# A change to a kernel

A Trainium2 kernel in Tile. Each change is traced through the code before it is run; then its result is given, and at the end why.

## The inputs

From the reference program:

~~~python
D_MODEL = 1024
BATCH = 1
SEQ = 512
DEPTH = 1
CHUNK = 64
Q_BLOCK = 128
D_FF = 2816
FFN_RES_WEIGHT = 0.5
ADA_SUBLAYERS = 3
ADA_WIDTH = ADA_SUBLAYERS * 3 * D_MODEL
MLA_HEADS = 8
MLA_Q_RANK = 256
MLA_KV_RANK = 128
MLA_NOPE = 64
MLA_ROPE = 32
MLA_V = 64
ROPE_THETA = 10000.0
CA_HEADS = 8
CA_HEAD_DIM = 64
CA_LEFT_CHUNKS = 8
CA_BAND = CA_LEFT_CHUNKS + 1
MAX_REL_DIST = 256
CA_WIDTH = CA_HEADS * CA_HEAD_DIM
MLA_OUT_WIDTH = MLA_HEADS * MLA_V
W_IN_COLS = MLA_Q_RANK + MLA_KV_RANK + MLA_ROPE + 3 * CA_WIDTH + 2 * D_MODEL
EPS = 1e-6
NEG_INF = -1e30
kernel_name = "hybrid_mla_chunkattn_macaron_adaln"
_drawn_inputs = setup_inputs
def setup_inputs(seed: int = 0) -> dict:
    key = jax.random.key(seed)
    ks = jax.random.split(key, 24)
    L, D = DEPTH, D_MODEL
    def w(k, shape, fan_in, mult=1.0):
        return jax.random.normal(k, shape, jnp.float32) * (mult * fan_in ** -0.5)
    def gain(k, shape):
        return 1.0 + 0.1 * jax.random.normal(k, shape, jnp.float32)
    offsets = jax.random.randint(ks[2], (BATCH, 1), 0, 64, dtype=jnp.int32) * CHUNK
    positions = offsets + jnp.arange(SEQ, dtype=jnp.int32)[None, :]
    return {
        "x": jax.random.normal(ks[0], (BATCH, SEQ, D), jnp.float32),
        "c": jax.random.normal(ks[1], (BATCH, D), jnp.float32),
        "positions": positions,
        "w_ada": w(ks[3], (L, D, ADA_WIDTH), D),
        "b_ada": 0.1 * jax.random.normal(ks[4], (L, ADA_WIDTH), jnp.float32),
        "ffn1_norm": gain(ks[5], (L, D)),
        "ffn1_w_in": w(ks[6], (L, D, 2 * D_FF), D),
        "ffn1_w_out": w(ks[7], (L, D_FF, D), D_FF),
        "mix_norm": gain(ks[8], (L, D)),
        "w_in": w(ks[9], (L, D, W_IN_COLS), D),
        "mla_q_norm": gain(ks[10], (L, MLA_Q_RANK)),
        "mla_w_uq": w(ks[11], (L, MLA_Q_RANK, MLA_HEADS * (MLA_NOPE + MLA_ROPE)), MLA_Q_RANK),
        "mla_kv_norm": gain(ks[12], (L, MLA_KV_RANK)),
        "mla_w_ukv": w(ks[13], (L, MLA_KV_RANK, MLA_HEADS * (MLA_NOPE + MLA_V)), MLA_KV_RANK),
        "rel_bias": 0.5 * jax.random.normal(ks[14], (L, 2 * MAX_REL_DIST + 1, CA_HEADS), jnp.float32),
        "w_branch_a": w(ks[15], (L, MLA_OUT_WIDTH, D), MLA_OUT_WIDTH),
        "w_branch_b": w(ks[16], (L, CA_WIDTH, D), CA_WIDTH),
        "w_out": w(ks[17], (L, D, D), D),
        "ffn2_norm": gain(ks[18], (L, D)),
        "ffn2_w_in": w(ks[19], (L, D, 2 * D_FF), D),
        "ffn2_w_out": w(ks[20], (L, D_FF, D), D_FF),
        "final_norm": gain(ks[21], (D,)),
    }
def setup_inputs(seed=0):
    import zlib
    import numpy as np
    out = dict(_drawn_inputs(seed))
    spreads = {}
    factors = {'mix_norm': 2.803, 'mla_q_norm': 8.0, 'mla_kv_norm': 3.27}
    for name, (base, spread) in spreads.items():
        noise = np.random.default_rng([zlib.crc32(name.encode()), seed]).standard_normal(out[name].shape)
        drawn = base * np.exp(spread * noise) if base else spread * noise
        out[name] = __import__('jax').numpy.asarray(drawn.astype(out[name].dtype))
    for name, factor in factors.items():
        out[name] = (out[name] * factor).astype(out[name].dtype)
    return out
~~~

## The kernel

This version passes the check below. Parts that the changes do not touch are left out, as marked.

~~~python
import math
from contextlib import ExitStack
import numpy as np
import concourse.bass as bass
import concourse.tile as tile
from concourse import mybir
from concourse.masks import make_identity
F32 = mybir.dt.float32
F32R = mybir.dt.float32r
I32 = mybir.dt.int32
AF = mybir.ActivationFunctionType
ALU = mybir.AluOpType
AX = mybir.AxisListType
PSUM = bass.MemoryType.PSUM
P = 128
S = 512
D = 1024
NT = S // P
KT = D // P
FF = 2816
NF = FF // P
F0 = 3
HEADS = 8
NOPE, ROPE = 64, 32
QD = NOPE + ROPE
HROPE = ROPE // 2
LAT = 256 + 128 + 32
EPS = 1e-6
BIG = 1e30
MLA_SCALE = QD ** -0.5
CA_SCALE = 64 ** -0.5
COL_FFN1, COL_MIX, COL_FFN2, COL_Q, COL_KV, COL_C = 0, 8, 16, 24, 26, 27
COL_B = 35
EARLY = 2
GA = 5
MLA_PLAN = "f2 t0 f2 t1 s0 s1 f1 v0 s2 f1 t2 v1 f2 s3 t3 f1 v2 f1 v3"
TURN_PLAN = "f2 t0 f2 t1 s0 s1 f2 v0 s2 f2 t2 v1 f2 s3 t3 f2 v2 f2 v3"
CA_PLAN = "f2 t0 f2 t1 s0 s1 f2 s2 f2 v0 t2 f2 v1 s3 t3 f2 v2 f1 v3"
END_PLAN = "f3 t0 f2 t1 s0 s1 f2 v0 s2 f2 t2 v1 f2 s3 t3 f2 v2 f0 v3"
NCOL = COL_B + 72
def split_bits(value, bits, parts):
    out = []
    for _ in range(parts - 1):
        _, e = math.frexp(value)
        q = 2.0 ** (e - bits)
        piece = math.floor(value / q) * q
        out.append(piece)
        value -= piece
    out.append(float(np.float32(value)))
    return out
class Head:
    def __init__(self, blk, h, scores, mask, v, out):
        self.blk, self.nc, self.h, self.scores_into, self.mask, self.out = blk, blk.nc, h, scores, mask, out
        self.probs = blk.sc4((P, 10 * P))
        self.st = blk.stat()
        self.v = v
        self.offs = [P * (qi * (qi + 1) // 2) for qi in range(NT)]
        self.pts = {}
    def scores(self, qi):
        nc = self.nc
        n, o = (qi + 1) * P, self.offs[qi]
        s = self.blk.bank("s")
        self.scores_into(s, qi, n)
        p = self.probs[:, o:o + n]
        low, tot, inv = (self.st[:, 4 * qi + i:4 * qi + i + 1] for i in range(3))
        nc.vector.tensor_tensor_reduce(
            p, s[:, :n], self.mask[:, (NT - 1 - qi) * P:], 1.0, 3.0e38, ALU.add, ALU.min, low)
        nc.scalar.activation(p, p, AF.Exp, scale=-1.0, bias=low, accum_out=tot)
        nc.vector.reciprocal(inv, tot)
        nc.vector.tensor_scalar(p, p, inv, None, op0=ALU.mult)
    def turn(self, kb):
        nc = self.nc
        n = (NT - kb) * P
        pt = self.blk.bank("t")
        for i, qi in enumerate(range(kb, NT)):
            o = self.offs[qi] + kb * P
            nc.tensor.transpose(pt[:, i * P:(i + 1) * P], self.probs[:, o:o + P], self.blk.ident)
        pair = self.blk.slot([P, 2, 512], F32R, "pt")
        ph, pl = pair[:, 0], pair[:, 1]
        nc.scalar.copy(ph[:, :n], pt[:, :n])
        nc.vector.tensor_tensor(pl[:, :n], pt[:, :n], ph[:, :n].bitcast(F32), op=ALU.subtract)
        self.pts[kb] = ph, pl
    def values(self, kb):
        mm = self.nc.tensor.matmul
        if kb == 0:
            self.vs = self.blk.v_parts(self.v, self.h)
            self.o = self.blk.bank("o")
        n = (NT - kb) * P
        for i, part in enumerate(self.pts[kb]):
            mm(self.o[:, kb * P:], self.vs[:, kb], part[:, :n], start=kb == 0 and i == 0, stop=kb == NT - 1 and i == 1)
    def finish(self):
        nc, blk, h = self.nc, self.blk, self.h
        o32, b = blk.o32[:, h // 2 % 2], (h % 2) * 64
        main, rest = slice(b, b + 64), slice(64 - b, 128 - b)
        nc.scalar.copy(o32[main], self.o[rest])
        nc.vector.tensor_tensor(o32[main], self.o[main], o32[main], op=ALU.add)
        if h % 2:
            self.out.append(blk.slot([P, 2, S], F32R, "o_hl"))
            blk.split(o32, self.out[-1][:, 0], self.out[-1][:, 1])
class Fill:
    def __init__(self, ahead):
        self.jobs, self.ready, self.run, self.ahead = [], [], None, ahead
    def add(self, prepare, run):
        self.jobs.append((prepare, run))
    def look(self, n):
        while self.jobs and len(self.ready) < n:
            prepare, run = self.jobs.pop(0)
            self.ready.append((run, prepare()))
# ... lines 109 to 122 left out
    def drain(self):
        self(1 << 30)
class Block:
    def __init__(self, tc, io, ctx):
        self.tc, self.nc, self.io = tc, tc.nc, io
        nc = self.nc
        self.fix = ctx.enter_context(tc.tile_pool(name="fix", bufs=1))
        self.ring = ctx.enter_context(tc.tile_pool(name="ring", bufs=3))
        self.main = ctx.enter_context(tc.tile_pool(name="main", bufs=NF))
        self.ps = ctx.enter_context(tc.tile_pool(name="ps", bufs=2, space=PSUM))
        fix = self.fix
        self.x = fix.tile([P, NT, D], F32, tag="x16", name="x_sb")
        dram = ctx.enter_context(tc.tile_pool(name="dram", bufs=1, space=bass.MemoryType.DRAM))
        self.x_home = [dram.tile([P, D], F32, name=f"x_home{t}") for t in range(NT)]
        self.hH = fix.tile([P, KT, S], F32R, name="h_hi")
        self.hL = fix.tile([P, KT, S], F32R, name="h_lo")
        self.ident = fix.tile([P, P], F32, name="ident")
        self.ones = fix.tile([P, P], F32R, name="ones")
        self.cols = fix.tile([P, NCOL], F32, name="cols_sb")
        self.cact = fix.tile([P, KT], F32, name="cact")
        self.neghalf = fix.tile([P, 4], F32, name="neghalf")
        self.scale = [fix.tile([P, KT], F32, name=f"scale{i}") for i in range(3)]
        self.shift = [fix.tile([P, KT], F32, name=f"shift{i}") for i in range(3)]
        self.cos = fix.tile([P, NT, HROPE], F32, name="cos_sb")
        self.sin = fix.tile([P, NT, HROPE], F32, name="sin_sb")
        self.ss = fix.tile([P, NT, 2], F32, name="ss")
        self.rstd = fix.tile([P, NT], F32, name="rstd")
# ... lines 150 to 152 left out
    def bank(self, tag):
        return self.ps.tile([P, 512], F32, tag=tag, name="ps_" + tag, bufs={"mm": 3, "o": 1}.get(tag, 2))
    def slot(self, shape, dtype, name):
        return self.main.tile(list(shape), dtype, tag="slot", name=name, bufs=NF)
    def sc4(self, shape=(P, D), dtype=F32):
        return self.ring.tile(list(shape), dtype, tag="sc4", name="sc4")
    def raw(self, n, src):
        t = self.ring.tile([P, n], F32, tag="raw", name="raw", bufs=4)
        self.nc.sync.dma_start(t, src)
        return t
    def split(self, src, hi, lo, low_engine=None):
        nc = self.nc
        nc.scalar.copy(hi, src)
        (low_engine or nc.vector).tensor_tensor(lo, src, hi.bitcast(F32), op=ALU.subtract)
    def unit(self, n, src, low_engine=None, store=None):
        raw = self.raw(n, src)
        if store:
            hi, lo = (store([P, n], F32R, "w" + p) for p in "hl")
        else:
            hi = self.ring.tile([P, n], F32R, tag="wh", name="wh")
            lo = self.ring.tile([P, n], F32R, tag="wl", name="wl")
        self.split(raw, hi, lo, low_engine or self.low_engine)
        return hi, lo
    def mm3(self, ps, lhs, rhs, start, stop):
        (lh, ll), (rh, rl) = lhs, rhs
        mm = self.nc.tensor.matmul
        mm(ps, lh, rh, start=start, stop=False)
        mm(ps, lh, rl, start=False, stop=False)
        mm(ps, ll, rh, start=False, stop=stop)
    def rsqrt(self, out, mean):
        nc = self.nc
        n = mean.shape[-1]
        nc.gpsimd.tensor_tensor(out, mean, self.neghalf[:, :n], op=ALU.pow)
    def square_half(self, t, hf, junk):
        self.nc.scalar.activation(
            junk, self.x[:, t, hf * 512:(hf + 1) * 512], AF.Square,
            scale=1.0 / 32.0, accum_out=self.ss[:, t, hf:hf + 1])
    def token_rstd(self, t):
        nc = self.nc
        nc.vector.tensor_scalar(self.ss[:, t, 0:1], self.ss[:, t, 0:1], EPS, None, op0=ALU.add)
        nc.vector.tensor_tensor(self.ss[:, t, 0:1], self.ss[:, t, 0:1], self.ss[:, t, 1:2], op=ALU.add)
        self.rsqrt(self.rstd[:, t:t + 1], self.ss[:, t, 0:1])
    def norm_token(self, t, which, xn):
        nc = self.nc
        nc.vector.tensor_scalar(xn, self.x[:, t], self.rstd[:, t:t + 1], None, op0=ALU.mult)
        h32 = xn.rearrange("p (k c) -> p k c", k=KT)
        for g in range(2):
            pt = self.bank("t")
            for j in range(4):
                nc.tensor.transpose(pt[:, j * P:(j + 1) * P], xn[:, (4 * g + j) * P:(4 * g + j + 1) * P], self.ident)
            for j in range(4):
                k = 4 * g + j
                sc, sh = self.scale[which][:, k:k + 1], self.shift[which][:, k:k + 1]
                if j == 0:
                    nc.vector.tensor_scalar(h32[:, k], pt[:, j * P:(j + 1) * P], sc, sh, op0=ALU.mult, op1=ALU.add)
                else:
                    nc.scalar.activation(h32[:, k], pt[:, j * P:(j + 1) * P], AF.Identity, scale=sc, bias=sh)
        ts = slice(t * P, (t + 1) * P)
        self.split(h32, self.hH[:, :, ts], self.hL[:, :, ts])
    def ada_step(self, acc, j, w, first=False):
        if first:
            self.nc.vector.tensor_scalar(acc, w, self.cact[:, j:j + 1], None, op0=ALU.mult)
        else:
            self.nc.vector.scalar_tensor_tensor(acc, w, self.cact[:, j:j + 1], acc, op0=ALU.mult, op1=ALU.add)
    def ada_columns(self, acc, vec):
        nc = self.nc
        res = self.ring.tile([P, KT], F32, tag="adac", name="adac", bufs=2)
        for g in range(0, KT, 4):
            pt = self.bank("t")
            for j in range(4):
                nc.tensor.transpose(pt[:, j * P:(j + 1) * P], acc[:, (g + j) * P:(g + j + 1) * P], self.ident)
            nc.vector.tensor_reduce(res[:, g:g + 4], pt.rearrange("p (j c) -> p j c", j=4), axis=AX.X, op=ALU.add)
        b = COL_B + KT * vec
        nc.vector.tensor_tensor(res, res, self.cols[:, b:b + KT], op=ALU.add)
        return res
    def ada_rows(self, acc, out):
        nc = self.nc
        hi, lo = self.sc4(dtype=F32R), self.sc4(dtype=F32R)
        self.split(acc, hi, lo)
        for hf in range(2):
            cs = slice(hf * 512, (hf + 1) * 512)
            ps = self.bank("t")
            nc.tensor.matmul(ps, self.ones, hi[:, cs], start=True, stop=False)
            nc.tensor.matmul(ps, self.ones, lo[:, cs], start=False, stop=True)
            nc.scalar.mul(out[:, cs], ps, 0.5)
    def ada_vector(self, vec):
        io, nc = self.io, self.nc
        layer, kind = divmod(vec, 3)
        acc = self.main.tile([P, D], F32, tag="ada", name="ada_acc", bufs=1)
        if kind == 2:
            nc.gpsimd.memset(acc, 0.0)
            nc.scalar.dma_start(acc[0:1], io["b_ada"][:, vec * D:(vec + 1) * D])
        for j in range(KT):
            self.ada_step(acc, j, self.raw(D, io["w_ada"][j * P:(j + 1) * P, vec * D:(vec + 1) * D]), j == 0 and kind < 2)
            yield
        if kind == 2:
            self.gate[layer] = self.fix.tile([P, D], F32, tag="gate", name="gate_bc", bufs=2)
            self.ada_rows(acc, self.gate[layer])
        else:
            res = self.ada_columns(acc, vec)
            if kind == 0:
                nc.vector.tensor_copy(self.shift[layer], res)
            else:
                col = (COL_FFN1, COL_MIX, COL_FFN2)[layer]
                nc.vector.scalar_tensor_tensor(
                    self.scale[layer], res, 1.0, self.cols[:, col:col + KT], op0=ALU.add, op1=ALU.mult)
        yield
    def vectors(self, vecs):
        for vec in vecs:
            yield from self.ada_vector(vec)
    @staticmethod
    def advance(gen, n):
        for _ in range(n):
            next(gen, None)
    def rope_angles(self):
        nc, io = self.nc, self.io
        n = NT * HROPE
        work = self.sc4((P, 4, n))
        pos_i = self.ring.tile([P, NT], I32, tag="posi", name="pos_i", bufs=1)
        freq, pos = work[:, 3, :HROPE], work[:, 3, HROPE:HROPE + NT]
        nc.scalar.dma_start(pos_i, io["pos"])
        nc.scalar.dma_start(freq, io["freq"])
        nc.vector.tensor_copy(pos, pos_i)
        ang, q, r = (work[:, i] for i in range(3))
        for t in range(NT):
            nc.vector.tensor_scalar(ang[:, t * HROPE:(t + 1) * HROPE], freq, pos[:, t:t + 1], None, op0=ALU.mult)
        magic = 1.5 * 2.0 ** 23
        nc.vector.tensor_scalar(q, ang, 1.0 / (2.0 * math.pi), magic, op0=ALU.mult, op1=ALU.add)
        nc.vector.tensor_scalar(q, q, magic, None, op0=ALU.subtract)
        big = magic * 2.0 ** 11
        nc.vector.tensor_scalar(r, q, big, big, op0=ALU.add, op1=ALU.subtract)
        nc.vector.tensor_tensor(q, q, r, op=ALU.subtract)
        for piece in split_bits(2.0 * math.pi, 12, 4):
            for part in (r, q):
                nc.vector.scalar_tensor_tensor(ang, part, -piece, ang, op0=ALU.mult, op1=ALU.add)
        lim = 3.1415925
        nc.vector.tensor_scalar(ang, ang, lim, -lim, op0=ALU.min, op1=ALU.max)
        sin = self.sin.rearrange("p t f -> p (t f)")
        cos = self.cos.rearrange("p t f -> p (t f)")
        nc.scalar.activation(sin, ang, AF.Sin)
        nc.scalar.activation(q, ang, AF.Sin, scale=0.5)
        nc.vector.tensor_tensor(q, q, q, op=ALU.mult)
        nc.vector.tensor_scalar(cos, q, -2.0, 1.0, op0=ALU.mult, op1=ALU.add)
    def start(self):
        nc, io = self.nc, self.io
        nc.scalar.dma_start(self.cols, io["cols"])
        engines = {getattr(mybir.EngineType, e) for e in ("PE", "SP", "DVE", "Activation", "Pool")}
        with self.tc.manual_schedule(engines=engines):
            return self.first_units()
    def first_units(self):
        nc, io = self.nc, self.io
        ones = self.ones.bitcast(F32)[:, 0:1]
        gain, bsc = self.cols[:, COL_FFN1:COL_FFN1 + KT], self.cols[:, COL_B + KT:COL_B + 2 * KT]
        base = self.ring.tile([P, KT], F32, tag="adac", name="base", bufs=2)
        banks = [self.bank(tag) for tag in ("mm", "mm", "mm", "o", "s", "s")]
        turned = [self.slot([P, 2, S], F32, "xn_t") for _ in range(KT // 2)]
        xns = [self.slot([P, D], F32, "xn0") for _ in range(NT)]
        accs, raws, units, pts, pas = {}, {}, {}, {}, {}
        def load_ada(k):
            parts = []
            for g in range(2):
                parts.append(self.slot([P, D], F32, "w_first"))
                nc.sync.dma_start(parts[-1], io["w_first"][k, g])
            accs[k] = self.slot([P, 2 * P], F32, "ada0"), parts
        def load_w(k):
            raws[k] = self.raw(2 * F0 * P, io["w1_first"][k])
        def split_w(k):
            hi = self.ring.tile([P, 2 * F0 * P], F32R, tag="wh", name="wh")
            lo = self.ring.tile([P, 2 * F0 * P], F32R, tag="wl", name="wl")
            self.split(raws.pop(k), hi, lo, nc.gpsimd)
            units[k] = hi, lo
        def steps(k, js):
            if k < KT:
                acc, parts = accs[k]
                for j in js:
                    self.ada_step(acc, j, parts[j // 4][:, j % 4 * 2 * P:(j % 4 + 1) * 2 * P], j == 0)
        def turn(k, ts=range(NT)):
            if k not in pts:
                pts[k] = self.bank("t")
            for t in ts:
                nc.tensor.transpose(pts[k][:, t * P:(t + 1) * P], xns[t][:, k * P:(k + 1) * P], self.ident)
        def keep(k):
            nc.scalar.copy(turned[k // 2][:, k % 2], pts.pop(k))
        def gather(k):
            acc, _ = accs.pop(k)
            pas[k] = self.bank("t")
            for i in range(2):
                nc.tensor.matmul(pas[k][:, i:i + 1], acc[:, i * P:(i + 1) * P], ones, start=True, stop=True)
        def vectors(k):
            pa = pas.pop(k)
            sh, sc = self.shift[0][:, k:k + 1], self.scale[0][:, k:k + 1]
            nc.vector.tensor_scalar(sh, pa[:, 0:1], self.cols[:, COL_B + k:COL_B + k + 1], None, op0=ALU.add)
            nc.vector.tensor_scalar(sc, pa[:, 1:2], gain[:, k:k + 1], base[:, k:k + 1], op0=ALU.mult, op1=ALU.add)
            return sc, sh
        def modulate(k, src, sc, sh, between=None):
            h32 = self.sc4((P, S)) if k < KT - 1 else self.main.tile([P, S], F32, tag="ada", name="h32", bufs=1)
            nc.scalar.activation(h32, src, AF.Identity, scale=sc, bias=sh)
            if between:
                between()
            self.split(h32, self.hH[:, k], self.hL[:, k])
        def mms(k, group):
            (hi, lo), (h, l) = units[k], (self.hH[:, k], self.hL[:, k])
            for n, (left, right) in enumerate(((hi, h), (hi, l), (lo, h))):
                for i in group:
                    nc.tensor.matmul(banks[i], left[:, i * P:(i + 1) * P], right,
                                     start=k == 0 and n == 0, stop=k == KT - 1 and n == 2)
        def square(t):
            nc.scalar.activation(xns[t], self.x[:, t], AF.Square, scale=1.0 / 32.0, accum_out=self.ss[:, t, 0:1])
        def rstd(t):
            nc.vector.tensor_scalar(self.ss[:, t, 1:2], self.ss[:, t, 0:1], EPS, None, op0=ALU.add)
            self.rsqrt(self.rstd[:, t:t + 1], self.ss[:, t, 1:2])
        def normed(t):
            nc.vector.tensor_scalar(xns[t], self.x[:, t], self.rstd[:, t:t + 1], None, op0=ALU.mult)
        load_ada(0)
        for t in range(NT):
# ... lines 368 to 391 left out
        turn(0, (2, 3))
        modulate(0, pts.pop(0), sc, sh, lambda: steps(1, range(4)))
        split_w(0)
        turn(1, (2, 3))
# ... lines 396 to 402 left out
        for k in range(KT):
# ... lines 404 to 406 left out
            pairs = [((k + 2, j + 4), (k + 3, j)) for j in range(4)]
            def ahead(js):
                for j in js:
                    for kk, jj in pairs[j]:
                        steps(kk, (jj,))
            early = EARLY if k else 3
            mms(k, range(early))
            if k < KT - 1:
                gather(k + 1)
                sc, sh = vectors(k + 1)
                modulate(k + 1, turned[(k + 1) // 2][:, (k + 1) % 2], sc, sh, lambda: ahead(range(2)))
                ahead(range(2, 4))
            if k + 3 < KT:
                turn(k + 3)
                keep(k + 3)
            if k + 2 < KT:
                split_w(k + 2)
            mms(k, range(early, 2 * F0))
        return banks
    def swiglu(self, psg, psu):
        nc = self.nc
        sc = self.sc4((P, 2, S))
        nc.scalar.activation(sc[:, 0], psg, AF.Silu)
        nc.vector.tensor_tensor(sc[:, 1], sc[:, 0], psu, op=ALU.mult)
        act = self.slot([P, 2, S], F32R, "act")
        self.split(sc[:, 1], act[:, 0], act[:, 1])
        return act
    def ffn_up(self, w1, fs, side, early=0):
        jobs = [(f, gu) for f in fs for gu in range(2)]
        ps, units, acts = {}, {}, []
        def mms(job, ns):
            hi, lo = units[job]
            for k in range(KT):
                cs = slice(k * P, (k + 1) * P)
                self.mm3(ps[job][:, ns], (hi[:, cs], lo[:, cs]), (self.hH[:, k, ns], self.hL[:, k, ns]),
                         k == 0, k == KT - 1)
        for i, job in enumerate(jobs):
            f, gu = job
            units[job] = self.unit(D, w1[f, gu])
            ps[job] = self.bank("o" if f % 2 and gu else "mm")
            if i < early:
                mms(job, slice(0, S // 2))
                if i < early - 1:
                    continue
                for late in jobs[:early]:
                    mms(late, slice(S // 2, S))
            else:
                mms(job, slice(0, S))
            while len(acts) < len(fs) and (fs[len(acts)], 1) in ps:
                n = fs[len(acts)]
                acts.append(self.swiglu(ps[n, 0], ps[n, 1]))
                side(n)
        return acts
    def down(self, lhs, nk, w2, gate, tail, after, store=None):
        nc = self.nc
        nu = nk // 2
        def mms(u, unit, t, ps):
            hi, lo = unit
            for j in range(2):
                k = 2 * u + j
                cs = slice(j * 512, (j + 1) * 512)
                self.mm3(ps[t], lhs(k, t), (hi[:, cs], lo[:, cs]), k == 0, k == nk - 1)
        for hf in range(2):
            cs = slice(hf * 512, (hf + 1) * 512)
            ps = [self.bank(tag) for tag in (("mm", "mm", "mm", "o") if hf else ("s", "s", "t", "t"))]
            held = []
            for u in range(nu):
                unit = self.unit(D, w2[hf][:, 2 * u:2 * u + 2], store=store if hf else None)
                if u < nu - (tail if hf else 1):
                    for t in range(NT):
                        mms(u, unit, t, ps)
                else:
                    held.append((u, unit))
            for t in range(NT):
                for u, unit in held:
                    mms(u, unit, t, ps)
                y32 = self.sc4()
                y = y32[:, cs]
                nc.vector.tensor_tensor(y, ps[t], gate[:, cs], op=ALU.mult)
                nc.vector.tensor_tensor(self.x[:, t, cs], self.x[:, t, cs], y, op=ALU.add)
                self.square_half(t, hf, y)
                if hf:
                    self.token_rstd(t)
                    after(t, y32)
    def v_parts(self, v, h):
        nc = self.nc
        vs = self.vs[:, h % 2]
        o = (h % 2) * 64
        for i in range(2):
            src, dst = v[i][:, :, h * 64:(h + 1) * 64], vs[:, 2 * i:2 * i + 2]
            hi, lo = dst[:, :, o:o + 64], dst[:, :, 64 - o:128 - o]
            nc.scalar.copy(hi, src)
            nc.gpsimd.tensor_tensor(lo, src, hi.bitcast(F32), op=ALU.subtract)
        return vs
    def projection(self, src, evacuate):
        def run(unit):
            hi, lo = unit
            ps = self.bank("mm")
            for k in range(KT):
                cs = slice(k * P, (k + 1) * P)
                self.mm3(ps, (hi[:, cs], lo[:, cs]), (self.hH[:, k], self.hL[:, k]), k == 0, k == KT - 1)
                if k == KT - 1:
                    evacuate(ps)
                yield
        self.fill.add(lambda: self.unit(D, src), run)
    def branch(self, o, src, evacuate):
        def run(unit, m0):
            hi, lo = unit
            for m in (m0, m0 + 1):
                ps = self.bank("mm")
                for k in range(4):
                    cs = slice((m - m0) * 512 + k * P, (m - m0) * 512 + (k + 1) * P)
                    self.mm3(ps, (hi[:, cs], lo[:, cs]), (o[k][:, 0], o[k][:, 1]), k == 0, k == 3)
                    if k == 3:
                        evacuate(m, ps)
                    yield
        return [(lambda m0=m0: self.unit(D, src[:, m0:m0 + 2]), lambda unit, m0=m0: run(unit, m0)) for m0 in range(0, KT, 2)]
    def stat(self):
        return self.main.tile([P, 16], F32, tag="stat", name="stat", bufs=4)
    def latents(self, t, wlat, lat_q, lat_kv, kpe):
        nc = self.nc
        ts = slice(t * P, (t + 1) * P)
        ps = self.bank("s")
        for k in range(KT):
            hi, lo = wlat[k // 2]
            cs = slice(k % 2 * LAT, (k % 2 + 1) * LAT)
            self.mm3(ps[:, :LAT], (self.hH[:, k, ts], self.hL[:, k, ts]), (hi[:, cs], lo[:, cs]), k == 0, k == KT - 1)
        st = self.stat()
        lat = self.sc4((P, 2, 384))
        nc.scalar.activation(lat[:, 0, :256], ps[:, :256], AF.Square, scale=1.0 / 16.0, accum_out=st[:, 0:1])
        nc.scalar.activation(lat[:, 0, 256:], ps[:, 256:384], AF.Square, accum_out=st[:, 1:2])
        nc.vector.tensor_scalar(st[:, 1:2], st[:, 1:2], 1.0 / 128.0, None, op0=ALU.mult)
        nc.vector.tensor_scalar(st[:, 0:2], st[:, 0:2], EPS, None, op0=ALU.add)
        self.rsqrt(st[:, 2:4], st[:, 0:2])
        nc.vector.tensor_scalar(lat[:, 0, :256], ps[:, :256], st[:, 2:3], None, op0=ALU.mult)
        nc.vector.tensor_scalar(lat[:, 0, 256:], ps[:, 256:384], st[:, 3:4], None, op0=ALU.mult)
        nc.scalar.copy(kpe[:, t], ps[:, 384:LAT])
        yield
        pt = self.bank("mm")
        for j in range(3):
            js = slice(j * P, (j + 1) * P)
            nc.tensor.transpose(pt[:, js], lat[:, 0, js], self.ident)
        for j in range(3):
            js = slice(j * P, (j + 1) * P)
            nc.scalar.mul(lat[:, 1, js], pt[:, js], self.cols[:, COL_Q + j:COL_Q + j + 1])
        both = lat[:, 1, :256].rearrange("p (j c) -> p j c", j=2)
        self.split(both, lat_q[0][:, :, ts], lat_q[1][:, :, ts])
        self.split(lat[:, 1, 256:], lat_kv[:, 0, ts], lat_kv[:, 1, ts])
    def rotate(self, v, cos, sin, shape):
        x1, x2 = v
        a, b, c, d = (self.rot[:, i, :math.prod(shape)] for i in range(4))
        if len(shape) > 1:
            a, b, c, d = (z.rearrange("p (h f) -> p h f", h=shape[0]) for z in (a, b, c, d))
        tt = self.nc.vector.tensor_tensor
        tt(a, x1, cos, op=ALU.mult)
        tt(b, x2, sin, op=ALU.mult)
        tt(c, x1, sin, op=ALU.mult)
        tt(d, x2, cos, op=ALU.mult)
        tt(x1, a, b, op=ALU.subtract)
        tt(x2, c, d, op=ALU.add)
    def mla_inputs(self, kpe):
        nc, io, fill = self.nc, self.io, self.fill
        wlat = []
        for u in range(4):
            raw = self.raw(2 * LAT, io["w_lat"][:, 2 * u:2 * u + 2])
            wlat.append([self.slot([P, 2 * LAT], F32R, "wlat") for _ in range(2)])
            self.split(raw, *wlat[-1])
        lat_q = [self.slot([P, 2, S], F32R, "lat_q") for _ in range(2)]
        lat_kv = self.slot([P, 2, S], F32R, "lat_kv")
        self.rot = self.main.tile([P, 4, HEADS * HROPE], F32, tag="ada", name="rot", bufs=1)
        groups = ((0, 512), (512, 256))
        wq_tiles = [self.slot([P, 2, 512], F32R, "wq") for _ in range(3)]
        wq = [[(wq_tiles[k], slice(0, 512)), (wq_tiles[2], slice(k * 256, (k + 1) * 256))] for k in range(2)]
        wkv = [self.slot([P, 2, 512], F32R, "wkv") for _ in range(2)]
        for k in range(2):
            raw = self.raw(768, io["w_uq"][:, k])
            for (tile_, cs), (o, n) in zip(wq[k], groups):
                self.split(raw[:, o:o + n], tile_[:, 0, cs], tile_[:, 1, cs])
        raw = self.raw(D, io["w_ukv"])
# ... lines 586 to 588 left out
        def queries(t):
            ts = slice(t * P, (t + 1) * P)
            q_tok.append(self.slot([P, HEADS * QD], F32, "q_tok"))
            q = q_tok[t]
            for g, (o, n) in enumerate(groups):
                ps = self.bank("mm")
                for k in range(2):
                    tile_, cs = wq[k][g]
                    self.mm3(ps[:, :n], (lat_q[0][:, k, ts], lat_q[1][:, k, ts]), (tile_[:, 0, cs], tile_[:, 1, cs]),
                             k == 0, k == 1)
                nc.scalar.mul(q[:, o:o + n], ps[:, :n], -MLA_SCALE)
# ... lines 600 to 602 left out
            self.rotate((v[:, :, NOPE:NOPE + HROPE], v[:, :, NOPE + HROPE:]), cos, sin, [HEADS, HROPE])
        def keys_values(t):
            ts = slice(t * P, (t + 1) * P)
            for g, (dst, name) in enumerate(((k_tok, "k_tok"), (v_a, "v_a"))):
                if t % 2 == 0:
                    dst.append(self.slot([P, 2, 512], F32, name))
                ps = self.bank("mm")
                self.mm3(ps, (lat_kv[:, 0, ts], lat_kv[:, 1, ts]), (wkv[g][:, 0], wkv[g][:, 1]), True, True)
                nc.scalar.copy(dst[t // 2][:, t % 2], ps)
        parts = []
        for t in range(NT):
            nc.scalar.dma_start(self.x_home[t], self.x[:, t])
            parts.append(self.latents(t, wlat, lat_q, lat_kv, kpe))
        first = lambda t: next(parts[t])
        def second(t):
            next(parts[t], None)
            self.rotate((kpe[:, t, :HROPE], kpe[:, t, HROPE:]), self.cos[:, t], self.sin[:, t], [HROPE])
        first(0)
        first(1)
        second(0)
        first(2)
        second(1)
        queries(0)
        keys_values(0)
        first(3)
# ... lines 628 to 639 left out
    def ca_pair(self, pr):
        nc, io = self.nc, self.io
        pair = []
        def evacuate(kind, ps):
            if not kind:
                pair.append([self.slot([P, 2, S], F32R, "ca_q")])
            else:
                pair[0] += [self.slot([P, 2, S], F32R, "ca_k") for _ in range(2)]
            for i in range(2):
                m, o = slice(i * 64, i * 64 + 64), slice(64 - i * 64, 128 - i * 64)
# ... lines 650 to 660 left out
        for kind in range(2):
            self.projection(io["w_ca"][kind, pr], lambda ps, kind=kind: evacuate(kind, ps))
        return pair
    def ca_values(self, v_b):
        nc, io = self.nc, self.io
        def run(units, c):
            for t in range(NT):
                ts = slice(t * P, (t + 1) * P)
                ps = self.bank("mm")
                for k in range(KT):
                    hi, lo = units[k // 4]
                    cs = slice(k % 4 * 256, (k % 4 + 1) * 256)
                    self.mm3(ps[:, :256], (self.hH[:, k, ts], self.hL[:, k, ts]), (hi[:, cs], lo[:, cs]), k == 0, k == KT - 1)
                    if k == KT - 1:
                        nc.scalar.copy(v_b[t // 2][:, t % 2, c * 256:(c + 1) * 256], ps[:, :256])
                    if k % 2:
                        yield
        for c in range(2):
            self.fill.add(lambda c=c: [self.unit(D, io["w_cav"][c][:, 4 * u:4 * u + 4]) for u in range(2)],
                          lambda units, c=c: run(units, c))
    def cycle(self, cur, nxt, plan):
        if nxt:
            nxt = nxt()
        for op in plan.split():
            if op[0] == "f":
                self.fill(int(op[1:]))
            elif op[0] == "s":
                if nxt:
                    nxt.scores(int(op[1]))
            else:
                getattr(cur, {"t": "turn", "v": "values"}[op[0]])(int(op[1]))
        cur.finish()
        return nxt
    def mix(self, after):
        nc = self.nc
        self.fill = Fill(2)
        with self.tc.manual_schedule(engines={mybir.EngineType.PE}):
            merged = self.attention()
        self.low_engine = nc.vector
        self.x = self.fix.tile([P, NT, D], F32, tag="x16", name="x_back")
        for t in range(NT):
            nc.scalar.dma_start(self.x[:, t], self.x_home[t])
        def lhs(k, t):
            ts = slice(t * P, (t + 1) * P)
            return merged[k][:, 0, ts], merged[k][:, 1, ts]
        self.down(lhs, KT, self.io["w_out"], self.gate[1], KT // 2, after, store=self.slot)
    def attention(self):
        nc, io, fill = self.nc, self.io, self.fill
        gate = []
        def gate_a(m, ps):
            if not gate:
                gate.append(self.fix.tile([P, KT, S], F32, tag="x16", name="gate_a"))
            nc.scalar.activation(gate[0][:, m], ps, AF.Tanh, scale=0.5)
        pairs = [self.ca_pair(0)]
        v_b = [self.slot([P, 2, 512], F32, "v_b") for _ in range(2)]
        self.ca_values(v_b)
        for m in range(KT):
            if m == GA:
                pairs.append(self.ca_pair(1))
            self.projection(io["w_gate"][0, m], lambda ps, m=m: gate_a(m, ps))
        kpe = self.main.tile([P, NT, ROPE], F32, tag="kpe", name="kpe", bufs=1)
        q_tok, k_tok, v_a = self.mla_inputs(kpe)
        self.low_engine = nc.gpsimd
        masks = self.slot([P, 2, 512], F32, "masks")
        self.vs = self.fix.tile([P, 2, NT, P], F32R, tag="gate", name="vs", bufs=2)
        self.o32 = self.main.tile([P, 2, 512], F32, tag="ada", name="o32", bufs=1)
        zmask = masks[:, 0]
        nc.gpsimd.memset(zmask, 0.0)
        nc.gpsimd.memset(zmask[:64, 448:], BIG)
        kT = self.slot([P, 2, S], F32R, "kT")
        qT = self.slot([P, 2, S], F32R, "qT")
        pk = self.bank("t")
        for t in range(NT):
            nc.tensor.transpose(pk[:ROPE, t * P:(t + 1) * P], kpe[:, t], self.ident)
        nc.scalar.copy(kT[NOPE:QD, 0], pk[:ROPE])
        nc.vector.tensor_tensor(kT[NOPE:QD, 1], pk[:ROPE], kT[NOPE:QD, 0].bitcast(F32), op=ALU.subtract)
# ... lines 737 to 739 left out
        def mla_head(h):
# ... lines 741 to 751 left out
            def scores(s, qi, n):
                qs = slice(qi * P, (qi + 1) * P)
                self.mm3(s[:, :n], (qh[:, qs], ql[:, qs]), (kh[:QD, :n], kl[:QD, :n]), True, True)
            return Head(self, h, scores, zmask, v_a, o_a)
        def ca_head(h):
            while not pairs[h // 2] or len(pairs[h // 2][0]) < 3:
                fill(1)
            q, *ks = pairs[h // 2][0]
# ... lines 760 to 764 left out
            def scores(s, qi, n):
                qs = slice(qi * P, (qi + 1) * P)
                nc.tensor.matmul(s[:, :n], q[:, h % 2, qs], k[:, 0, :n], start=True, stop=False)
                nc.tensor.matmul(s[:, :n], q[:, h % 2, qs], k[:, 1, :n], start=False, stop=True)
            return Head(self, h, scores, bias, v_b, o_b)
        cur = mla_head(0)
# ... lines 771 to 774 left out
        for h in range(1, HEADS):
            cur = self.cycle(cur, lambda: mla_head(h), MLA_PLAN)
        def gated_a(m, ps):
            nc.vector.scalar_tensor_tensor(gate[0][:, m], gate[0][:, m], 1.0, ps, op0=ALU.add, op1=ALU.mult)
        ya = self.branch(o_a, io["w_br_a"], gated_a)
        fill.jobs += ya[:1]
        pairs += [self.ca_pair(2), self.ca_pair(3)]
        fill.jobs += ya[1:]
        cur = self.cycle(cur, lambda: ca_head(0), TURN_PLAN)
        for h in range(1, HEADS):
            cur = self.cycle(cur, lambda: ca_head(h), CA_PLAN)
        merged = {}
        tbs = {}
        def gate_b(m, ps):
            tbs[m] = self.sc4((P, 2, 512))
            nc.scalar.activation(tbs[m][:, 0], ps, AF.Tanh, scale=0.5)
        def merge(m, ps):
            tb = tbs.pop(m)
            nc.vector.scalar_tensor_tensor(tb[:, 1], tb[:, 0], 1.0, ps, op0=ALU.add, op1=ALU.mult)
            nc.gpsimd.tensor_tensor(tb[:, 0], tb[:, 1], gate[0][:, m], op=ALU.add)
            merged[m] = self.slot([P, 2, S], F32R, "merged")
            self.split(tb[:, 0], merged[m][:, 0], merged[m][:, 1])
        yb = self.branch(o_b, io["w_br_b"], merge)
        for m in range(KT):
            self.projection(io["w_gate"][1, m], lambda ps, m=m: gate_b(m, ps))
            if m % 2:
                fill.jobs.append(yb[m // 2])
        self.cycle(cur, None, END_PLAN)
        fill.drain()
        return merged
    def build(self):
        nc, io = self.nc, self.io
        self.gate = {}
        self.low_engine = nc.vector
        banks = self.start()
        acts = [self.swiglu(banks[2 * i], banks[2 * i + 1]) for i in range(F0)]
        self.rope_angles()
        gen = self.vectors((2, 4, 3, 5, 7, 6))
        acts += self.ffn_up(io["w1a"], range(F0, NF), lambda f: self.advance(gen, 3))
        self.advance(gen, 99)
        def lhs(k, t):
            ts = slice(t * P, (t + 1) * P)
            return acts[k][:, 0, ts], acts[k][:, 1, ts]
        self.down(lhs, NF, io["w2a"], self.gate[0], 3, lambda t, xn: self.norm_token(t, 1, xn))
        self.mix(lambda t, xn: self.norm_token(t, 2, xn))
        fin = self.fix.tile([P, D], F32, tag="gate", name="final_gain", bufs=2)
        nc.scalar.dma_start(fin, io["final"].to_broadcast([P, D]))
        def finish(t, o32):
            for hf in range(2):
                cs = slice(hf * 512, (hf + 1) * 512)
                nc.vector.scalar_tensor_tensor(
                    o32[:, cs], self.x[:, t, cs], self.rstd[:, t:t + 1], fin[:, cs], op0=ALU.mult, op1=ALU.mult)
                nc.sync.dma_start(io["out"][t * P:(t + 1) * P, cs], o32[:, cs])
        gen = self.vectors((8,))
        acts[:] = self.ffn_up(io["w1b"], range(NF), lambda f: self.advance(gen, f >= 4), early=3)
        self.advance(gen, 99)
        self.down(lhs, NF, io["w2b"], self.gate[2], 3, finish)
def emit(tc, io):
    with ExitStack() as ctx:
        Block(tc, io, ctx).build()
def pack(inputs):
    a = {k: np.asarray(v) for k, v in inputs.items()}
    c = np.ascontiguousarray
    out = {}
    out["x"] = c(a["x"][0])
    col = lambda v: v.reshape(-1, P).T
    out["cols"] = c(np.concatenate([
        col(a["ffn1_norm"][0]), col(a["mix_norm"][0]), col(a["ffn2_norm"][0]),
# ... lines 843 to 849 left out
    for tag, n in (("a", "ffn1"), ("b", "ffn2")):
        w1 = a[n + "_w_in"][0].reshape(KT, P, 2, NF, P)
        out["w1" + tag] = c(w1.transpose(3, 2, 1, 0, 4).reshape(NF, 2, P, D))
        if tag == "a":
            out["w1_first"] = c(w1[:, :, :, :F0].transpose(0, 1, 3, 2, 4).reshape(KT, P, 2 * F0 * P))
        w2 = a[n + "_w_out"][0].reshape(NF, P, 2, 512)
        out["w2" + tag] = c(w2.transpose(2, 1, 0, 3))
    w = a["w_in"][0]
    kmaj = lambda m: m.reshape(KT, P, -1).transpose(1, 0, 2)
    out["w_lat"] = c(kmaj(w[:, :LAT]))
    tiles = lambda m: m.reshape(KT, P, -1, P).transpose(2, 1, 0, 3).reshape(-1, P, D)
    out["w_ca"] = c(np.stack([tiles(w[:, LAT:LAT + 512]), tiles(w[:, LAT + 512:LAT + 1024])]))
    out["w_cav"] = c(kmaj(w[:, LAT + 1024:LAT + 1536]).reshape(P, KT, 2, 256).transpose(2, 0, 1, 3))
# ... lines 863 to 870 left out
    for n in ("a", "b"):
        out["w_br_" + n] = c(a["w_branch_" + n][0].reshape(4, P, KT, P).transpose(1, 2, 0, 3).reshape(P, KT, 512))
    out["w_out"] = c(a["w_out"][0].reshape(KT, P, 2, 512).transpose(2, 1, 0, 3))
    out["final"] = c(a["final_norm"][None])
    return out
FREQ = (
# ... lines 877 to 880 left out
def kernel(**inputs):
# ... lines 882 to 885 left out
    io = {}
    for name, v in arrays.items():
        io[name] = nc.dram_tensor(name, v.shape, mybir.dt.from_np(v.dtype), kind="ExternalInput").ap()
    io["out"] = nc.dram_tensor("out", (S, D), F32, kind="ExternalOutput").ap()
    with tile.TileContext(nc) as tc:
        emit(tc, io)
    r = run_bass_kernel_spmd(nc, [arrays], core_ids=[0])
    return r.results[0]["out"].reshape(1, S, D)
~~~

## The check

Each version is built for the chip and then run in the instruction-level simulator with its race detector on. The run must end, and the outputs must be finite and agree with the reference within bounds. A version can fail by a data race, a semaphore race, a deadlock, NaN or inf, wrong values, a read of memory that it has not written, or a refusal by the build. The simulator fills memory that was never written with NaN and refuses most reads of bytes that still belong to an earlier tile. Tile gives a tile its slot at its first write; tiles of one tag take their slots in the order in which the code first writes them, while other ready work may be reordered; a deadlock over slots is found when the kernel is built.

## Change 1, to the kernel above

~~~diff
--- before.py
+++ after.py
@@ -32,6 +32,9 @@
 COL_FFN1, COL_MIX, COL_FFN2, COL_Q, COL_KV, COL_C = 0, 8, 16, 24, 26, 27
 COL_B = 35
 EARLY = 2
+LAG_DOWN, LAG_OUT = 2, 0
+EARLY_UP, FLUSH_UP = 4, (0, 2)
+FLUSH_LAT = {0: 2, 1: 1}
 GA = 5
 MLA_PLAN = "f2 t0 f2 t1 s0 s1 f1 v0 s2 f1 t2 v1 f2 s3 t3 f1 v2 f1 v3"
 TURN_PLAN = "f2 t0 f2 t1 s0 s1 f2 v0 s2 f2 t2 v1 f2 s3 t3 f2 v2 f2 v3"
@@ -195,6 +198,12 @@
     def norm_token(self, t, which, xn):
         nc = self.nc
         nc.vector.tensor_scalar(xn, self.x[:, t], self.rstd[:, t:t + 1], None, op0=ALU.mult)
+        self.pending.append(lambda: self.turn_token(t, which, xn))
+    def flush(self):
+        if self.pending:
+            self.pending.pop(0)()
+    def turn_token(self, t, which, xn):
+        nc = self.nc
         h32 = xn.rearrange("p (k c) -> p k c", k=KT)
         for g in range(2):
             pt = self.bank("t")
@@ -245,6 +254,7 @@
         for j in range(KT):
             self.ada_step(acc, j, self.raw(D, io["w_ada"][j * P:(j + 1) * P, vec * D:(vec + 1) * D]), j == 0 and kind < 2)
             yield
+        yield True
         if kind == 2:
             self.gate[layer] = self.fix.tile([P, D], F32, tag="gate", name="gate_bc", bufs=2)
             self.ada_rows(acc, self.gate[layer])
@@ -263,7 +273,8 @@
     @staticmethod
     def advance(gen, n):
         for _ in range(n):
-            next(gen, None)
+            if next(gen, None):
+                break
     def rope_angles(self):
         nc, io = self.nc, self.io
         n = NT * HROPE
@@ -431,7 +442,7 @@
         act = self.slot([P, 2, S], F32R, "act")
         self.split(sc[:, 1], act[:, 0], act[:, 1])
         return act
-    def ffn_up(self, w1, fs, side, early=0):
+    def ffn_up(self, w1, fs, side, early=0, flush=()):
         jobs = [(f, gu) for f in fs for gu in range(2)]
         ps, units, acts = {}, {}, []
         def mms(job, ns):
@@ -445,6 +456,8 @@
             units[job] = self.unit(D, w1[f, gu])
             ps[job] = self.bank("o" if f % 2 and gu else "mm")
             if i < early:
+                if i in flush:
+                    self.flush()
                 mms(job, slice(0, S // 2))
                 if i < early - 1:
                     continue
@@ -457,12 +470,12 @@
                 acts.append(self.swiglu(ps[n, 0], ps[n, 1]))
                 side(n)
         return acts
-    def down(self, lhs, nk, w2, gate, tail, after, store=None):
+    def down(self, lhs, nk, w2, gate, tail, after, lag=0, store=None):
         nc = self.nc
         nu = nk // 2
-        def mms(u, unit, t, ps):
+        def mms(u, unit, t, ps, js=(0, 1)):
             hi, lo = unit
-            for j in range(2):
+            for j in js:
                 k = 2 * u + j
                 cs = slice(j * 512, (j + 1) * 512)
                 self.mm3(ps[t], lhs(k, t), (hi[:, cs], lo[:, cs]), k == 0, k == nk - 1)
@@ -478,8 +491,10 @@
                 else:
                     held.append((u, unit))
             for t in range(NT):
-                for u, unit in held:
-                    mms(u, unit, t, ps)
+                for n, (u, j) in enumerate((u, j) for u in range(len(held)) for j in range(2)):
+                    if hf and t > 1 and n == lag:
+                        self.flush()
+                    mms(*held[u], t, ps, (j,))
                 y32 = self.sc4()
                 y = y32[:, cs]
                 nc.vector.tensor_tensor(y, ps[t], gate[:, cs], op=ALU.mult)
@@ -523,11 +538,13 @@
         return [(lambda m0=m0: self.unit(D, src[:, m0:m0 + 2]), lambda unit, m0=m0: run(unit, m0)) for m0 in range(0, KT, 2)]
     def stat(self):
         return self.main.tile([P, 16], F32, tag="stat", name="stat", bufs=4)
-    def latents(self, t, wlat, lat_q, lat_kv, kpe):
+    def latents(self, t, wlat, lat_q, lat_kv, kpe, flush):
         nc = self.nc
         ts = slice(t * P, (t + 1) * P)
         ps = self.bank("s")
         for k in range(KT):
+            if k == flush:
+                self.flush()
             hi, lo = wlat[k // 2]
             cs = slice(k % 2 * LAT, (k % 2 + 1) * LAT)
             self.mm3(ps[:, :LAT], (self.hH[:, k, ts], self.hL[:, k, ts]), (hi[:, cs], lo[:, cs]), k == 0, k == KT - 1)
@@ -612,7 +629,7 @@
         parts = []
         for t in range(NT):
             nc.scalar.dma_start(self.x_home[t], self.x[:, t])
-            parts.append(self.latents(t, wlat, lat_q, lat_kv, kpe))
+            parts.append(self.latents(t, wlat, lat_q, lat_kv, kpe, FLUSH_LAT.get(t)))
         first = lambda t: next(parts[t])
         def second(t):
             next(parts[t], None)
@@ -694,8 +711,7 @@
     def mix(self, after):
         nc = self.nc
         self.fill = Fill(2)
-        with self.tc.manual_schedule(engines={mybir.EngineType.PE}):
-            merged = self.attention()
+        merged = self.attention()
         self.low_engine = nc.vector
         self.x = self.fix.tile([P, NT, D], F32, tag="x16", name="x_back")
         for t in range(NT):
@@ -703,7 +719,7 @@
         def lhs(k, t):
             ts = slice(t * P, (t + 1) * P)
             return merged[k][:, 0, ts], merged[k][:, 1, ts]
-        self.down(lhs, KT, self.io["w_out"], self.gate[1], KT // 2, after, store=self.slot)
+        self.down(lhs, KT, self.io["w_out"], self.gate[1], KT // 2, after, LAG_OUT, store=self.slot)
     def attention(self):
         nc, io, fill = self.nc, self.io, self.fill
         gate = []
@@ -806,16 +822,22 @@
         nc, io = self.nc, self.io
         self.gate = {}
         self.low_engine = nc.vector
+        self.pending = []
         banks = self.start()
+        with self.tc.manual_schedule(engines={mybir.EngineType.PE}):
+            self.layer(banks)
+    def layer(self, banks):
+        nc, io = self.nc, self.io
         acts = [self.swiglu(banks[2 * i], banks[2 * i + 1]) for i in range(F0)]
         self.rope_angles()
         gen = self.vectors((2, 4, 3, 5, 7, 6))
         acts += self.ffn_up(io["w1a"], range(F0, NF), lambda f: self.advance(gen, 3))
-        self.advance(gen, 99)
+        for _ in range(3):
+            self.advance(gen, 99)
         def lhs(k, t):
             ts = slice(t * P, (t + 1) * P)
             return acts[k][:, 0, ts], acts[k][:, 1, ts]
-        self.down(lhs, NF, io["w2a"], self.gate[0], 3, lambda t, xn: self.norm_token(t, 1, xn))
+        self.down(lhs, NF, io["w2a"], self.gate[0], 3, lambda t, xn: self.norm_token(t, 1, xn), LAG_DOWN)
         self.mix(lambda t, xn: self.norm_token(t, 2, xn))
         fin = self.fix.tile([P, D], F32, tag="gate", name="final_gain", bufs=2)
         nc.scalar.dma_start(fin, io["final"].to_broadcast([P, D]))
@@ -826,8 +848,9 @@
                     o32[:, cs], self.x[:, t, cs], self.rstd[:, t:t + 1], fin[:, cs], op0=ALU.mult, op1=ALU.mult)
                 nc.sync.dma_start(io["out"][t * P:(t + 1) * P, cs], o32[:, cs])
         gen = self.vectors((8,))
-        acts[:] = self.ffn_up(io["w1b"], range(NF), lambda f: self.advance(gen, f >= 4), early=3)
-        self.advance(gen, 99)
+        acts[:] = self.ffn_up(io["w1b"], range(NF), lambda f: self.advance(gen, f >= 4), early=EARLY_UP, flush=FLUSH_UP)
+        for _ in range(3):
+            self.advance(gen, 99)
         self.down(lhs, NF, io["w2b"], self.gate[2], 3, finish)
 def emit(tc, io):
     with ExitStack() as ctx:
~~~

### Trace

1. The diff, hunk by hunk.
 - Constants: `LAG_DOWN, LAG_OUT = 2, 0`, `EARLY_UP, FLUSH_UP = 4, (0, 2)`, `FLUSH_LAT = {0: 2, 1: 1}`.
 - `norm_token` is cut in two. The scaling of `xn` stays, while the transposes (PSUM tag `t`) and the `split` into `hH`/`hL` become a queued `turn_token`, run by `flush`.
 - `ada_vector` gains `yield True` before its closing work, and `advance` breaks on a true value.
 - `ffn_up` gains `flush`, which runs inside the early jobs.
 - `down` gains `lag` and `js`. Held units are walked one j at a time, with a flush for t > 1 in hf=1.
 - `latents` gains a flush at a given k.
 - `mix` loses its PE `manual_schedule`; `build` now puts one around all of `layer`.
 - `build` sets `self.pending`; `layer` calls `advance(gen, 99)` three times after each `ffn_up`, and calls the second `ffn_up` with `early=EARLY_UP`, 4 where it was 3.

2. Names and signatures. `self.pending = []` is set before `self.start()`, and no norm is queued earlier. `down(lhs, nk, w2, gate, tail, after, lag=0, store=None)` gets `LAG_DOWN` and `LAG_OUT` in seventh place, with `store=self.slot` by keyword. The last call passes no lag, and `finish` queues nothing, so its flushes find an empty list. `mms(*held[u], t, ps, (j,))` expands to u, unit, t, ps, js, which matches. `k == flush` with `FLUSH_LAT.get(2)` is `k == None`, which is false.

3. Is `self.gate[0]` finished before the first `down`? Each vector of (2, 4, 3, 5, 7, 6) yields 8 steps, then True, then once more after closing. `ffn_up` calls `advance(gen, 3)` 19 times.
 - Calls 1, 2 and 3 take vector 2 up to its True.
 - Call 4 closes it and takes two steps of the next; calls 5 and 6 finish that vector's eight steps; call 7 meets its True.
 - True is thus met at calls 3, 7, 11, 15 and 19.
 - The first `advance(gen, 99)` closes vector five and brings the sixth to True. The second closes it and runs out; the third does nothing.

 All six vectors are complete, `gate[0]` having been written at call 4. For `vectors((8,))` there are 18 single advances against 10 yields, so `gate[2]` is complete too.

4. Do queued `xn` tiles starve tag `sc4`, which has 3 slots? In the first `down`, hf=1:
 - t=0 writes y0 and queues 0; t=1 writes y1 and queues 1.
 - t=2: at n == 2 of six (u, j) entries, flush runs `turn_token(0)`. Then y2 is written.
 - t=3: flush runs token 1. Then y3 takes y0's slot, whose last reader is the `split` of token 0, already in the order before it.

 Tokens 2 and 3 stay queued, and y1's slot is free after token 1. In `latents(0)` the flush at k == 2 precedes `lat = self.sc4(...)`, and `latents(1)` flushes at k == 1. `lat` 0, 1 and 2 follow y1, y2 and y3, each with its readers ahead of it. These slots close.

5. Does a reader of `hH` run before its token is turned? `latents(0)` and `latents(1)` read tokens 0 and 1, turned inside `down`. `first(2)` and `first(3)` come after the two flushes in `first(0)` and `first(1)`. `projection` reads all 512 columns, but `fill.add` only appends a job, and none of the printed lines up to `first(1)` calls `fill`. `Fill.__call__` and parts of `mla_inputs` are left out and are not guessed at. `x` is read by the scaling, which was not deferred, so giving `x16` to `gate_a` later is unaffected.

6. PSUM of the flushes. In hf=1 the accumulators are `mm`, `mm`, `mm`, `o`, while `turn_token` uses `t`, two banks. The hf=0 half used `s, s, t, t`, and its `t` banks are evacuated by the hf=0 multiplications, which come earlier. In `latents` the open group sits in an `s` bank. The PSUM page of the Trainium skill says that a `first_mm` write clears bits over its own bank and quadrants; a transpose into a `t` bank therefore leaves the open groups alone.

7. Second `ffn_up`, PSUM side, `early=4`. Jobs are (0,0), (0,1), (1,0), (1,1). `"o" if f % 2 and gu else "mm"` gives mm, mm, mm, o: three `mm` banks and the single `o` bank. Four open jobs fit PSUM exactly. The two halves of each bank are separate column ranges and the first half's group ends before the second starts, so the second `start` costs no partial sum.

8. Second `ffn_up`, token side. At i=0 the flush turns token 2, and at i=2 it turns token 3. Early products use `slice(0, 256)`, tokens 0 and 1, already turned in `mix`'s `down` at t=2 and t=3 with lag 0. Late products use 256 to 512, all after both flushes. The data order is right.

9. Second `ffn_up`, weight side: do four early units fit their tag? `units[job] = self.unit(D, w1[f, gu])` passes no `store`, so `hi = self.ring.tile([P, n], F32R, tag="wh", name="wh")` is taken, and likewise `wl`. Neither gives `bufs`, and the pool is `tile_pool(name="ring", bufs=3)`: three slots each. By hand:
 - i=0: `wh` slot 0 is written; first-half matmuls of job 0; `continue` since 0 < 3.
 - i=1: slot 1, first half, `continue`.
 - i=2: slot 2, first half, `continue` since 2 < 3. With the old value 3, this trip ran the late loop, so three units sufficed.
 - i=3: a fourth `wh` and `wl` are needed. The free one must be job 0's, but job 0's `hi` and `lo` are read again by `mms(late, slice(S // 2, S))` in the late loop, which the code places after `mms(job, slice(0, S // 2))` of job 3.

 The wait chain: the `split` writing unit 3 waits for unit 0's release; that release waits for job 0's late matmuls; those stand on PE behind job 3's early matmuls; and these need unit 3.

10. Could PE run job 0's late matmuls earlier and break the chain? They depend on token 2 and 3 columns, turned at i=0 and i=2, and not on job 3, so a free scheduler could move them. But `with self.tc.manual_schedule(engines={mybir.EngineType.PE}):` now surrounds `self.layer(banks)`, whose body includes this `ffn_up`; PE keeps the code's order. In the former code the block covered only `attention`. The cycle is therefore closed on every schedule. The four `raw` slots do not help, since the cycle is in `wh`/`wl`.

11. Remaining places. `down` for `w2a` and `w2b` holds `tail` = 3 units, exactly the three slots, and requests no fourth until they are read. `mix`'s `down` holds four, but in hf=1 those come from `self.slot`, not from the ring. Neither adds a further cycle.

12. Weighing. The queue of turns, the `ada` generator, the PSUM banks and the `sc4` slots come out in order on the printed lines. The fault met is the fourth early unit in a three-slot tag, with PE order fixed by the enlarged block: a cycle over slots that should be found while the kernel is built, ahead of any numerical result. The forecast is a deadlock.

Verdict before the run: it deadlocks (chance of passing: 4 in 100).

### Result

The version deadlocked.

~~~text
DeadlockException: Deadlock detected!
Tile wh_6514 (needed by I-6516, InstTensorCopy from kernel.py::168) is waiting for a slot of tag 'wh' (without tag= or offset=, a tile's tag is its name) of pool 'ring' (bufs=3); all of that tag's slots are held by wh_6381, wh_6432, wh_6463.
Tile raw_6750 (needed by I-6751, InstDMACopy from kernel.py::164) is waiting for a slot of tag 'raw' (without tag= or offset=, a tile's tag is its name) of pool 'ring' (bufs=4); all of that tag's slots are held by raw_6512, raw_6651, raw_6682, raw_6719.
If the tiles on a line above must be live at the same time, raise bufs= for their tag or give some of them another tag.
  line 913, in kernel: with tile.TileContext(nc) as tc:
~~~

## Trying a fix

Step 9 found this: `wh_6381`, `wh_6432` and `wh_6463` are early units 0 to 2, and `wh_6514` is unit 3. The full `raw` tag, headed by `raw_6512`, follows from it. The fourth unit needs storage elsewhere; tag `slot` keeps all four early jobs without enlarging the ring.

~~~diff
--- before.py
+++ after.py
@@ -454,5 +454,5 @@
         for i, job in enumerate(jobs):
             f, gu = job
-            units[job] = self.unit(D, w1[f, gu])
+            units[job] = self.unit(D, w1[f, gu], store=self.slot if 3 <= i < early else None)
             ps[job] = self.bank("o" if f % 2 and gu else "mm")
             if i < early:
~~~

Only three early units now hold `wh` and `wl`; the fourth takes two of the 22 `slot` buffers, each 4 KiB per partition as its tiles are. The tiles of `merged` and of the stored `w_out` units are read earlier in PE order. The last two of the 22 `act` tiles need unit 3's slots, freed after its late products. Space does not grow. The remaining risk is an error later in the kernel that the deadlock hid. Chance of passing: 88 in 100.

The patched version passed the check.

The run confirms that four early jobs can stay once unit 3's `hi` and `lo` leave the ring; no chip ran this version. The patch cures the fault and gives up no hunk, only two `slot` buffers for a while. "The last two of the 22 `act` tiles need unit 3's slots" is too narrow: in the code's order unit 3 is read for the last time before the first `swiglu`, so its slots can serve any `act` tile that is first written after their release.

## Why change 1 failed

A tag's tiles share a fixed number of slots, and a slot is freed only after all accessors of its tile; if all the slots are held and each of their tiles has an accessor that must follow work that needs the next slot, no order exists. The count comes from the code's `bufs` and the build's message, the release rule from Tile. Before the change, `early=3` protected these lines: the late loop ran on trip 2, before a fourth unit was requested.

On a chip. The build stops while the instructions are being ordered, so no program exists and nothing reaches a chip.

The trace in hindsight. The forecast was right. Step 9 decided it by the slot count, and step 10 closed the cycle with the PE order. Recounted, step 3's generator calls hold (True at calls 3, 7, 11, 15 and 19), as do step 4's slots and step 7's four banks. Step 10's remark that the four `raw` slots do not help agrees with the message, where `raw` is full as well.

The patched version keeps every hunk of the change, four early jobs included. Its pass settles the doubts over the queued turns, the split `advance`, the `sc4` slots and the lagged flushes as far as the check goes, though no run tested them one by one. Step 5 left `Fill.__call__` and parts of `mla_inputs` open; the verdict did not rest on them.

To carry over. When a change raises the number of units kept live before their last readers run, count them against the `bufs` of the tag that holds them, and check whether a data dependency or a manual engine order puts the releasing reads behind the work that needs the next slot.
